# A change to a kernel

A Trainium2 kernel in Tile. Each change is traced through the code before it is run; then its result is given, and at the end why.

## The inputs

From the reference program:

~~~python
D_MODEL = 1024
BATCH = 1
SEQ = 512
DEPTH = 1
CHUNK = 64
N_META = 16
Q_BLOCK = 128
EPS = 1e-6
GLA_HEADS = 4
GLA_DK = 64
GLA_DV = 128
GLA_GATE_RANK = 16
GLA_TAU = 16.0
GLA_QK = GLA_HEADS * GLA_DK
GLA_VW = GLA_HEADS * GLA_DV
MLA_HEADS = 4
MLA_Q_RANK = 256
MLA_KV_RANK = 128
MLA_NOPE = 128
MLA_ROPE = 64
MLA_V = 128
MLA_OUT = MLA_HEADS * MLA_V
ROPE_BASE = 10000.0
D_MIX = GLA_VW + MLA_OUT
IN_WIDTHS = (GLA_QK, GLA_QK, GLA_VW, GLA_VW, GLA_GATE_RANK, MLA_Q_RANK, MLA_KV_RANK, MLA_ROPE)
D_IN = sum(IN_WIDTHS)
N_GROUPS = 8
EXPERTS_PER_GROUP = 8
N_EXPERTS = N_GROUPS * EXPERTS_PER_GROUP
TOP_K = 2
D_EXPERT = 512
MOE_BLOCK = 128
HG_HEADS = 8
HG_DK = 64
HG_DV = 64
HG_WIDTH = HG_HEADS * HG_DK
CONV_WIDTH = 512
CONV_K = 3
N_BRANCH = 2
PEER_HEADS = 8
PEER_NKEYS = 128
PEER_N = PEER_NKEYS * PEER_NKEYS
PEER_QDIM = 256
PEER_HALF = PEER_QDIM // 2
PEER_TOPK = 16
PEER_BLOCK = 128
IN_SPLITS = [HG_WIDTH] * 4 + [CONV_WIDTH] * 3 + [N_BRANCH * D_MODEL]
def setup_inputs(seed=0):
    out = dict(first_inputs(seed))
    for name, value in second_inputs(seed + 1).items():
        if name != "x":
            out[name + "_2"] = value
    return out
def setup_inputs(seed=0):
    import zlib
    import numpy as np
    out = dict(_drawn_inputs(seed))
    spreads = {}
    factors = {'mla_q_norm': 4.65,
     'mla_kv_norm': 3.791,
     'router_group_b': 11.61,
     'router_expert_b': 12.656,
     'hg_lb_logits_2': 4.142,
     'hg_out_norm_g_2': 12.171,
     'norm_final_g_2': 23.859,
     'gla_b_a': 3.236,
     'gla_out_norm': 6.238,
     'ffn_norm': 3.574,
     'norm_ffn_g_2': 10.805}
    for name, (base, spread) in spreads.items():
        noise = np.random.default_rng([zlib.crc32(name.encode()), seed]).standard_normal(out[name].shape)
        drawn = base * np.exp(spread * noise) if base else spread * noise
        out[name] = __import__('jax').numpy.asarray(drawn.astype(out[name].dtype))
    for name, factor in factors.items():
        out[name] = (out[name] * factor).astype(out[name].dtype)
    return out
~~~

## The kernel

This version passes the check below. Parts that the changes do not touch are left out, as marked.

~~~python
import math
from contextlib import ExitStack
from itertools import chain
import numpy as np
import concourse.bass as bass
import concourse.tile as tile
from concourse import mybir
from concourse._compat import with_exitstack
FT = mybir.dt.float32
FR = mybir.dt.float32r
BF = mybir.dt.bfloat16
F16 = mybir.dt.float16
# ... lines 13 to 16 left out
OP = mybir.AluOpType
AX = mybir.AxisListType
PS = bass.MemoryType.PSUM
D = 1024
T = 512
NM = 16
L = T + NM
HL = L // 2
# ... lines 25 to 27 left out
_VECS = [("mix_norm", 8), ("gla_b_a", 2), ("gla_out_norm", 4), ("mla_q_norm", 2), ("mla_kv_norm", 1),
         ("ffn_norm", 8), ("final_norm", 8), ("norm_mix_g_2", 8), ("lb0", 4), ("lb1", 4),
         ("hg_out_norm_g_2", 4), ("conv0", 4), ("conv1", 4), ("conv2", 4), ("norm_ffn_g_2", 8),
         ("norm_final_g_2", 8)]
VOFF = {}
# ... lines 33 to 37 left out
CONSTS = ["ident", "ones", "chunk_causal", "before", "blk4", "ones64"]
class K:
    pass
def _dbg(k, name, ap):
    if k.dbg is not None and name in k.dbg:
        k.nc.sync.dma_start(k.dbg[name], ap)
def split(k, pool, src, shape, tag, bufs, tags=None):
# ... lines 45 to 48 left out
    nc.scalar.activation(hi, src, AF.Copy)
    nc.vector.tensor_tensor(lo, src, hi.bitcast(FT), op=OP.subtract)
    return hi, lo
def mm3(k, outs, wh, wl, xh, xl, first=True, last=True):
    nc = k.nc
    kc = wh.shape[1]
    for c in range(kc):
        for n, (w, x) in enumerate(((wh, xh), (wh, xl), (wl, xh))):
# ... lines 57 to 59 left out
def phase_a(k):
    tc, nc, I = k.tc, k.nc, k.I
    hT = k.hT
    X0 = slice(NM, L)
    halves = (slice(0, HL), slice(HL, L))
    with ExitStack() as ctx:
        sb = ctx.enter_context(tc.tile_pool(name="a_sb", bufs=1, reuse_waits="tile"))
        wk = ctx.enter_context(tc.tile_pool(name="a_wk", bufs=2, reuse_waits="tile"))
        pools = ctx.enter_context(ExitStack())
        ps = pools.enter_context(tc.tile_pool(name="a_ps", bufs=2, reuse_waits="tile", space=PS))
        def pm(n=1, parts=128):
            if n == 1:
                t = ps.tile([128, 512], FT, name="mm", tag="mm", bufs=4)
            else:
                t = ps.tile([128, 2, 512], FT, name="uu", tag="uu", bufs=2)
            return t
        gain = lambda n, c: k.vecs[:, VOFF[n] + c:VOFF[n] + c + 1]
        xg = [sb.tile([128, 8, L], FR, name=f"xg{i}", tag="big", bufs=2) for i in range(2)]
        xh, xl = xg
        rstd = sb.tile([128, L], FT, name="rstd")
        pss = pm(2)
        rope = sb.tile([128, 2, L], FT, name="rope")
        wa2 = sb.tile([80, 256], FT, name="wa2")
        nc.scalar.dma_start(wa2[64:80], I["w_a2"])
        rmask = sb.tile([128, L], FT, name="rmask")
# ... lines 85 to 92 left out
        for c in range(8):
            g = gain("mix_norm", c)
            nc.scalar.activation(xh[:, c], hT[:, c], AF.Copy, scale=g)
            nc.vector.scalar_tensor_tensor(xl[:, c], hT[:, c], g, xh[:, c].bitcast(FT), op0=OP.mult,
                                           op1=OP.subtract)
            sq = wk.tile([128, L], FT, name="sq", tag="t528", bufs=5)
            (nc.vector if c % 4 == 3 else nc.gpsimd).tensor_tensor(sq, hT[:, c], hT[:, c], op=OP.mult)
            for i, s in enumerate(halves):
                group_sums(k, pss[:, i, :HL], c, sq[:, s])
        r2 = rstd.rearrange("p (a b) -> p a b", a=2)
        sq = wk.tile([128, L], FT, name="sums", tag="t528", bufs=5)
        nc.vector.tensor_copy(sq.rearrange("p (a b) -> p a b", a=2), pss[:, :, :HL])
        pss = pm(2)
        for i, s in enumerate(halves):
            nc.tensor.matmul(pss[:, i, :HL], k.pick.to_broadcast([128, 128]), sq[:, s], start=True, stop=True)
        nc.scalar.activation(r2, pss[:, :, :HL], AF.Sqrt, scale=1.0 / D, bias=k.eps)
        nc.vector.reciprocal(rstd, rstd)
        rcol = sb.tile([128, 5], FT, name="rcol")
        pc = pm()
        for j in range(5):
            t0 = NM + 128 * j if j < 4 else 0
            nc.tensor.transpose(pc[:, j * 16:j * 16 + 16], rstd[0:16, t0:t0 + 128], k.ident[0:16, 0:16])
        nc.vector.tensor_copy(rcol, pc[:, 0:80].rearrange("p (a b) -> p a b", b=16)[:, :, 0])
        def wunit(w, c0, M, kc=8):
            return split(k, wk, w[:, :, c0:c0 + M], [128, kc, M], f"w{kc}", 2)
        def evac(dst, p, s=None):
            if s is None:
                nc.vector.tensor_tensor(dst.rearrange("p (a b) -> p a b", a=2), p[:dst.shape[0], :, :HL],
                                        r2[:dst.shape[0]], op=OP.mult)
            else:
                nc.vector.tensor_tensor(dst, p, rstd[:, s], op=OP.mult)
        def unit528(w, c0, M, dst):
            wh, wl = wunit(w, c0, M)
# ... lines 126 to 134 stand in the diff
        nc.sync.dma_start(rope, I["rope"])
        X = sb.tile([80, L], FT, name="X")
        unit528(w, 128, 80, X)
        kv = sb.tile([128, L], FT, name="kv", tag="s2")
        unit528(w, 0, 128, kv)
        w = k.load(I["w_ink"], [128, 8, 256])
        kq = sb.tile([128, 4, L], FT, name="kq", tag="s10")
        kz, ql = kq[:, 0:2], kq[:, 2:4, :T]
        for c in range(2):
            unit528(w, 128 * c, 128, kz[:, c])
        _dbg(k, "kz", kz)
        _dbg(k, "rstd", rstd)
        b = sb.tile([128, 2, L], FT, name="b", tag="s4")
        for c in range(2):
            p = pm(2)
            for i, s in enumerate(halves):
                nc.tensor.matmul(p[:, i, :HL], wa2[64:80, 128 * c:128 * c + 128], X[64:80, s],
                                 start=True, stop=True)
            xa = wk.tile([128, L], FT, name="xa", tag="t528", bufs=5)
            e = wk.tile([128, L], FT, name="e", tag="t528", bufs=5)
            la = wk.tile([128, L], FT, name="la", tag="t528", bufs=5)
            v2 = lambda t: t.rearrange("p (a b) -> p a b", a=2)
            nc.scalar.activation(v2(xa), p[:, :, :HL], AF.Identity, bias=gain("gla_b_a", c))
            nc.scalar.activation(v2(e), p[:, :, :HL], AF.Abs, bias=gain("gla_b_a", c))
            nc.scalar.activation(e, e, AF.Exp, scale=-1.0)
            nc.scalar.activation(e, e, AF.Ln, bias=1.0)
            nc.vector.scalar_tensor_tensor(la, xa, 0.0, e, op0=OP.min, op1=OP.subtract)
            nc.vector.tensor_tensor_scan(b[:, c], rmask, la, 0.0, op0=OP.mult, op1=OP.add)
        w = k.load(I["w_inq"], [128, 8, 256])
        qz = sb.tile([128, 2, T], FT, name="qz")
        for c in range(2):
            unit512(w, 128 * c, qz[:, c])
        w = k.load(I["w_inql"], [128, 8, 256])
        for c in range(2):
            unit512(w, 128 * c, ql[:, c])
        bx = lambda c: b[:, c, X0].rearrange("p (a b) -> p a b", b=64)
        dec = sb.tile([128, 2, 8], FT, name="dec")
        ke = sb.tile([128, 2, T], FT, name="ke")
        k2 = sb.tile([128, 2, L], FT, name="k2")
        for c in range(2):
            last = bx(c)[:, :, 63:64]
            nc.scalar.activation(dec[:, c], bx(c)[:, :, 63], AF.Exp, scale=1.0 / 16)
            eb = wk.tile([128, T], FT, name="eb", tag="t528", bufs=5)
            en = wk.tile([128, T], FT, name="en", tag="t528", bufs=5)
            el = wk.tile([128, L], FT, name="el", tag="t528", bufs=5)
            nc.scalar.activation(eb, b[:, c, X0], AF.Exp, scale=1.0 / 16)
            nc.scalar.activation(en, b[:, c, X0], AF.Exp, scale=-1.0 / 16)
            nc.vector.tensor_tensor(el[:, X0].rearrange("p (a b) -> p a b", b=64),
                                    last.to_broadcast([128, 8, 64]), bx(c), op=OP.subtract)
            nc.vector.tensor_tensor(el[:, 0:NM], b[:, c, NM - 1:NM].to_broadcast([128, NM]), b[:, c, 0:NM],
                                    op=OP.subtract)
            nc.scalar.activation(el, el, AF.Exp, scale=1.0 / 16)
            nc.vector.scalar_tensor_tensor(qz[:, c], qz[:, c], 0.125, eb, op0=OP.mult, op1=OP.mult)
            nc.vector.tensor_tensor(ke[:, c], kz[:, c, X0], en, op=OP.mult)
            nc.vector.tensor_tensor(k2[:, c], kz[:, c], el, op=OP.mult)
        wv = [k.load(I["w_inv"][i], [128, 4, 512]) for i in range(2)]
        vz = sb.tile([128, 5, 512], FT, name="vz", tag="vz")
        pv = [pm() for _ in range(4)] + [pm(2)[:, 0]]
        for c in range(8):
            if c % 2 == 0:
                wh, wl = split(k, wk, wv[c // 4][:, c % 4:c % 4 + 2, :], [128, 2, 512], "w8", 2)
            for j in range(5):
                t0 = NM + 128 * j if j < 4 else 0
                for n, (x, w) in enumerate(((xh, wh), (xh, wl), (xl, wh))):
                    nc.tensor.matmul(pv[j], x[:, c, t0:t0 + 128], w[:, c % 2, :], start=c == 0 and n == 0,
                                     stop=c == 7 and n == 2)
        for j in range(5):
            pr = 128 if j < 4 else NM
            nc.scalar.activation(vz[:pr, j], pv[j][:pr], AF.Copy, scale=rcol[:pr, j:j + 1])
        def latent(z, n, cols, norm):
            kc = len(z)
            p = pm(2)
            sl = halves if cols == L else (slice(0, T),)
            for c in range(kc):
                sq = wk.tile([128, L], FT, name="sq2", tag="t528", bufs=5)
                nc.scalar.activation(sq[:, :cols], z[c], AF.Square)
                for i, s in enumerate(sl):
                    nc.tensor.matmul(p[:, i, :s.stop - s.start], k.ones, sq[:, s], start=c == 0, stop=c == kc - 1)
            rs = wk.tile([128, L], FT, name="rs", tag="t528", bufs=5)
            if cols == L:
                nc.scalar.activation(rs.rearrange("p (a b) -> p a b", a=2), p[:, :, :HL], AF.Sqrt,
                                     scale=1.0 / n, bias=k.eps)
            else:
                nc.scalar.activation(rs[:, :cols], p[:, 0], AF.Sqrt, scale=1.0 / n, bias=k.eps)
            nc.vector.reciprocal(rs[:, :cols], rs[:, :cols])
            hl = sb.tile([128, 2, kc, cols], FR, name=norm, tag="s5" if kc == 1 else "s8")
            hi, lo = hl[:, 0], hl[:, 1]
            for c in range(kc):
                y = wk.tile([128, L], FT, name="y", tag="t528", bufs=5)[:, :cols]
                nc.vector.scalar_tensor_tensor(y, z[c], gain(norm, c), rs[:, :cols], op0=OP.mult, op1=OP.mult)
# ... lines 225 to 246 stand in the diff
                    h = 2 * c + a
                    nc.tensor.matmul(at(i)[64 * a:64 * a + 64], k2t[r0:r1, j, 64 * h:64 * h + 64],
                                     vz[r0:r1, j, 128 * h:128 * h + 128], start=True, stop=True)
            nc.vector.tensor_copy(S[:, c, 0], at(0))
# ... lines 251 to 262 stand in the diff
        kn, qn = qkn[:, 0:4], qkn[:, 4:8, :T]
        vm = sb.tile([128, 5, 512], FT, name="vm", tag="s10")
        wh, wl = split(k, wk, wkv[:, :, 512:], [128, 1, 512], "w8", 2)
        for j in range(5):
            t0 = NM + 128 * j if j < 4 else 0
            p = pm()
            for n, (x, y) in enumerate(((kvh, wh), (kvh, wl), (kvl, wh))):
                nc.tensor.matmul(p, x[:, 0, t0:t0 + 128], y[:, 0], start=n == 0, stop=n == 2)
            pr = 128 if j < 4 else NM
            nc.scalar.activation(vm[:pr, j], p[:pr], AF.Copy)
        qr = sb.tile([128, 2, T], FT, name="qr", tag="s4")
        def query(u):
            wh, wl = split(k, wk, wqb[:, :, 128 * u:128 * u + 128], [128, 2, 128], "w8", 2)
            p = pm()
            mm3(k, [(p, slice(0, T))], wh, wl, qlh, qll)
            return p
        def mla_in(h):
            wh, wl = split(k, wk, wkv[:, :, 128 * h:128 * h + 128], [128, 1, 128], "w8", 2)
            p = pm(2)
            mm3(k, [(p[:, i, :HL], s) for i, s in enumerate(halves)], wh, wl, kvh, kvl)
            nc.scalar.activation(kn[:, h].rearrange("p (a b) -> p a b", a=2), p[:, :, :HL], AF.Copy)
            nc.vector.tensor_copy(qn[:, h], query(h))
            if h % 2 == 0:
                c = h // 2
                nc.vector.tensor_tensor(qr[:, c], query(4 + c), rope[:, 0, X0], op=OP.mult)
                t = wk.tile([128, T], FT, name="t", tag="t528", bufs=5)
                nc.vector.tensor_tensor(t, query(6 + c), rope[:, 1, X0], op=OP.mult)
                nc.vector.tensor_tensor(qr[:, c], qr[:, c], t, op=OP.add)
        mla_in(0)
        kr = sb.tile([128, L], FT, name="kr", tag="s2")
        t = wk.tile([128, L], FT, name="ts", tag="t528", bufs=5)
        nc.vector.tensor_copy(t[0:32], X[32:64])
        nc.vector.tensor_copy(t[32:64], X[0:32])
        nc.vector.tensor_tensor(kr[0:64], X[0:64], rope[0:64, 0], op=OP.mult)
        nc.vector.tensor_tensor(t[0:64], t[0:64], rope[0:64, 1], op=OP.mult)
# ... lines 298 to 333 stand in the diff
            rows = slice(64 * a, 64 * a + 64)
            N = NM + 128 * (j + 1)
            q = slice(128 * j, 128 * j + 128)
            p = pm(2)
            parts = [(0, 0, N)] if N <= 512 else [(0, 0, HL), (1, HL, L)]
            for n, (i, a0, a1) in enumerate(parts):
                nc.tensor.matmul(p[:, i, :a1 - a0], qn[:, h, q], kn[:, h, a0:a1], start=True, stop=False,
                                 skip_group_check=True)
                nc.tensor.matmul(p[:, i, :a1 - a0], qr[rows, c, q], kr[rows, a0:a1], start=False,
                                 stop=False, skip_group_check=True)
            i, a0, a1 = parts[-1]
            nc.tensor.matmul(p[:, i, a1 - a0 - 64:a1 - a0], mrow, nrow, start=False, stop=True,
                             skip_group_check=True)
            np_ = len(parts)
            w_ = parts[0][2]
            src = p[:, :np_, :w_]
            mx = wk.tile([128, 4], FT, name="mx", bufs=4)
            nc.vector.tensor_reduce(mx[:, 0:1], src, axis=AX.XY, op=OP.max, negate=True)
            nc.vector.tensor_scalar(mx[:, 1:2], mx[:, 0:1], scale, None, op0=OP.mult)
            P = wk.tile([128, L], FT, name="P", tag="P", bufs=3)
            Pv = P[:, :N]
            nc.scalar.activation(Pv.rearrange("p (a b) -> p a b", a=np_), src, AF.Exp, scale=scale,
                                 bias=mx[:, 1:2], accum_out=mx[:, 2:3])
            nc.vector.reciprocal(mx[:, 3:4], mx[:, 2:3])
            nc.vector.tensor_scalar(Pv, Pv, mx[:, 3:4], None, op0=OP.mult)
            return P
        def mla_out(h, j, P, po):
            pt = pm()
            pt2 = pm()
            nc.tensor.transpose(pt2[:NM, 0:128], P[:, 0:NM], k.ident)
            for kt in range(j + 1):
                nc.tensor.transpose(pt[:, 128 * kt:128 * kt + 128], P[:, NM + 128 * kt:NM + 128 * kt + 128], k.ident)
            PT = wk.tile([128, 5, 128], FT, name="PT", tag="PT", bufs=2)
            nc.scalar.activation(PT[:, 0:j + 1], pt[:, 0:128 * (j + 1)].rearrange("p (a b) -> p a b", b=128), AF.Copy)
            nc.vector.tensor_copy(PT[:NM, 4], pt2[:NM, 0:128])
            o = po[:, 128 * j:128 * j + 128]
            e = slice(128 * h, 128 * h + 128)
            for kt in range(j + 1):
                nc.tensor.matmul(o, vm[:, kt, e], PT[:, kt], start=kt == 0, stop=False, skip_group_check=True)
            nc.tensor.matmul(o, vm[:NM, 4, e], PT[:NM, 4], start=False, stop=True, skip_group_check=True)
        wo = [k.load(I["w_out"][i], [128, 2, 1024]) for i in range(2)]
        def gla_out(u):
            o = slice(128 * u, 128 * u + 128)
            wh, wl = (wk.tile([128, 4, 128], FR, name=f"wo{n}", tag=f"w8{n}", bufs=2) for n in "hl")
            for i in range(2):
                c = slice(2 * i, 2 * i + 2)
                nc.scalar.activation(wh[:, c], wo[i][:, :, o], AF.Copy)
                nc.vector.tensor_tensor(wl[:, c], wo[i][:, :, o], wh[:, c].bitcast(FT), op=OP.subtract)
            p = pm()
            mm3(k, [(p, slice(0, T))], wh, wl, gy[:, 0], gy[:, 1])
            nc.vector.tensor_tensor(hT[:, u, X0], hT[:, u, X0], p, op=OP.add)
# ... lines 385 to 396 stand in the diff
                    po = ps.tile([128, 512], FT, name="mm", tag="mm", bufs=4)
                mla_out(h, j, Ps.pop(i - ahead), po)
                if j == 3:
# ... lines 400 to 407 stand in the diff
        for c in range(4):
            if c % 2 == 0:
                w = k.load(I["w_out"][2 + c // 2], [128, 2, 1024])
            wh, wl = split(k, wk, w[:, c % 2], [128, 1024], "w8", 2)
            yh, yl = split(k, wk, Y[:, c], [128, T], "ys", 5, ("t528", "t528"))
            for u in range(8):
                o = slice(128 * u, 128 * u + 128)
                for n, (a, y) in enumerate(((wh, yh), (wh, yl), (wl, yh))):
                    nc.tensor.matmul(po[u], a[:, o], y, start=c == 0 and n == 0, stop=c == 3 and n == 2)
        for u in range(8):
            nc.vector.tensor_tensor(hT[:, u, X0], hT[:, u, X0], po[u], op=OP.add)
        _dbg(k, "h1T", hT[:, :, X0])
def group_sums(k, p, c, sq, w=None):
# ... lines 421 to 426 stand in the diff
def col_rsqrt(k, pool, v, tag, out=None):
    nc = k.nc
    tt, ts = nc.vector.tensor_tensor, nc.vector.tensor_scalar
    y, t = (pool.tile(list(v.shape), FT, name=f"{tag}{i}", bufs=1) for i in "yt")
    a = nc.scalar.activation(y, v, AF.Sqrt)
    nc.vector.reciprocal(y, y)
    tt(t, y, y, op=OP.mult)
    tt(t, t, v, op=OP.mult)
    ts(t, t, -0.5, 1.5, op0=OP.mult, op1=OP.add)
    out = y if out is None else out
    b = tt(out, y, t, op=OP.mult)
    k.behind = a.ins, b.ins
    return out
def col_rows(k, p, y):
    for j in range(T // 128):
        k.nc.tensor.matmul(p[:, 128 * j:128 * j + 128], y[:, j:j + 1].to_broadcast([128, 128]), k.ident,
                           start=True, stop=True)
def token_rstd(k, wk, ps, x, n, out, tag="sq"):
    nc = k.nc
    p = ps()
    for c in range(len(x)):
        sq = wk.tile([128, T], FT, name="sq", tag=tag, bufs=3)
        nc.scalar.activation(sq, x[c], AF.Square)
        nc.tensor.matmul(p, k.ones, sq, start=c == 0, stop=c == len(x) - 1)
    nc.scalar.activation(out, p, AF.Sqrt, scale=1.0 / n, bias=k.eps)
    nc.vector.reciprocal(out, out)
def phase_b(k):
    tc, nc, I = k.tc, k.nc, k.I
    G, E = 16, 64
    gain = lambda n, c: k.vecs[:, VOFF[n] + c:VOFF[n] + c + 1]
    hx = k.hT[:, :, NM:]
    with ExitStack() as ctx:
        sb = ctx.enter_context(tc.tile_pool(name="b_sb", bufs=1, reuse_waits="tile"))
        wk = ctx.enter_context(tc.tile_pool(name="b_wk", bufs=2, reuse_waits="tile"))
        ps = ctx.enter_context(tc.tile_pool(name="b_ps", bufs=1, reuse_waits="tile", space=PS))
        k.ring2 = (ctx.enter_context(tc.tile_pool(name="b_ring", bufs=10, reuse_waits="tile")), 10)
        def pm(tag="m", bufs=2):
            return ps.tile([128, 512], FT, name="p" + tag, tag=tag, bufs=bufs)
# ... lines 465 to 471 left out
        nc.vector.tensor_copy(onb, k.ones)
# ... lines 473 to 478 left out
        tt, ts, stt = nc.vector.tensor_tensor, nc.vector.tensor_scalar, nc.vector.scalar_tensor_tensor
        act = nc.scalar.activation
        gb = k.vecs[:, VOFF["ffn_norm"]:VOFF["ffn_norm"] + 8, None].to_broadcast([128, 8, 72])
        tt(wr, wr, gb, op=OP.mult)
        sums = pm("g", 1)
        lgp = [pm(tag) for tag in "xxoo"]
        for n, tag in enumerate(("xs", "xs", "yh", "yl")):
            sq = wk.tile([128, 2, T], FT, name="sq", tag=tag, bufs=1 + (tag == "xs"))
            for c in (2 * n, 2 * n + 1):
                act(sq[:, c % 2], hx[:, c], AF.Square)
                group_sums(k, sums, c, sq[:, c % 2])
        flat = lambda name, dt=FT: wk.tile([128, T], dt, name=name, tag="u", bufs=8)
        sq = flat("sums")
        nc.vector.tensor_copy(sq, sums)
        pt = pm("g", 1)
        group_cols(k, sq, pt)
        v = sb.tile([128, 4], FT, name="v")
        ts(v, pt[:, 0:4], 1.0 / D, EPS, op0=OP.mult, op1=OP.add)
        rstd = col_rsqrt(k, sb, v, "rs")
        u3 = [sb.tile([128, 4, D], BF, name=f"u{n}") for n in range(3)]
        def rows(c4):
            for j in range(4):
                p = pm("m") if c4 or j < 2 else pm("r", 1)
                for c in range(4):
                    nc.tensor.transpose(p[:, 128 * c:128 * c + 128], hx[:, 4 * c4 + c, 128 * j:128 * j + 128], k.ident)
                a, b, c = (u[:, j, 512 * c4:512 * c4 + 512] for u in u3)
                r = flat("r")
                act(a, p, AF.Copy)
                tt(r, p, a, op=OP.subtract)
                act(b, r, AF.Copy)
                nc.gpsimd.tensor_tensor(c, r, b, op=OP.subtract)
        rows(0)
# ... lines 511 to 514 left out
        for j in range(4):
            stt(lt[:, j], lgp[j][:, 0:72], rstd[:, j:j + 1], rb, op0=OP.mult, op1=OP.add)
# ... lines 517 to 519 left out
        bc = lambda ap, n: ap[:, :, None].to_broadcast([128, 4, n])
        t8 = sb.tile([128, 4, 8], FT, name="t8")
        io8 = iof[:, None, 0:8].to_broadcast([128, 4, 8])
        io64 = iof[:, None, 0:64].to_broadcast([128, 4, 64])
        nc.vector.tensor_reduce(col(0), gl, axis=AX.X, op=OP.max)
        tt(t8, gl, bc(col(0), 8), op=OP.is_equal)
        stt(t8, t8, -64.0, io8, op0=OP.mult, op1=OP.add)
# ... lines 527 to 533 left out
        for j in range(4):
            stt(ml[:, j].rearrange("p (a b) -> p a b", b=8), t9[:, j, :, None].to_broadcast([128, 8, 8]), NEG,
# ... lines 536 to 554 left out
        stt(place, pp[:, 0:256].rearrange("p (a b) -> p a b", a=4), 1.0, mask, op0=OP.add, op1=OP.mult)
        ts(place, place, -1.0, None, op0=OP.add)
        io32 = iof[:, None, 0:32].to_broadcast([128, 4, 32])
# ... lines 558 to 560 left out
        def gather(g, place=place, late=False):
            sg = wk.tile([128, 4, 4, 32], BF, name="sg", bufs=2)
            for j in range(4):
                behind.append(tt(sg[:, j], place[:, j, 4 * g:4 * g + 4, None].to_broadcast([128, 4, 32]), io32,
                                 op=OP.is_equal).ins)
            xs = wk.tile([128, 8, 128], FT, name="xs", bufs=2)
# ... lines 567 to 594 left out
        def experts(g, nxt, after=None, which=None, early=()):
            xs, fin = nxt
# ... lines 597 to 617 left out
            for half in range(2):
                ws = [k.load(I["expert_down"][4 * g + e, half], [128, 2, 1024], which) for e in range(4)]
                for f in range(2):
                    for n in range(2):
                        for e in range(4):
                            s = slice(32 * e, 32 * e + 32)
                            nc.tensor.matmul(pd[n][s], ht[:, 2 * half + f, s], ws[e][:, f, 512 * n:512 * n + 512],
                                             start=half == 0 and f == 0, stop=half == 1 and f == 1,
                                             skip_group_check=True)
# ... lines 627 to 692 left out
def phase_c(k):
    tc, nc, I = k.tc, k.nc, k.I
    gain = lambda n, c: k.vecs[:, VOFF[n] + c:VOFF[n] + c + 1]
    tt, ts, stt = nc.vector.tensor_tensor, nc.vector.tensor_scalar, nc.vector.scalar_tensor_tensor
    act = nc.scalar.activation
    hx = k.hT[:, :, NM:]
    with ExitStack() as ctx:
        sb = ctx.enter_context(tc.tile_pool(name="c_sb", bufs=1, reuse_waits="tile"))
        wk = ctx.enter_context(tc.tile_pool(name="c_wk", bufs=2, reuse_waits="tile"))
        ps = ctx.enter_context(tc.tile_pool(name="c_ps", bufs=1, reuse_waits="tile", space=PS))
        k.ring2 = (ctx.enter_context(tc.tile_pool(name="c_ring", bufs=2, reuse_waits="tile")), 2)
        hg = ctx.enter_context(ExitStack())
        hp = hg.enter_context(tc.tile_pool(name="c_hg", bufs=2, reuse_waits="tile"))
        def pm(tag="m", bufs=4):
            return ps.tile([128, 512], FT, name="p" + tag, tag=tag, bufs=4)
        def tmp(name, shape=(128, T), dt=FT):
            return wk.tile(list(shape), dt, name=name, tag="t", bufs=5)
# ... lines 710 to 714 left out
        sums = [pm("h") for _ in range(2)]
        for c in range(8):
            act(xh[:, c], hx[:, c], AF.Copy, scale=gg[:, 1, c:c + 1])
            stt(xl[:, c], hx[:, c], gg[:, 1, c:c + 1], xh[:, c].bitcast(FT), op0=OP.mult, op1=OP.subtract)
            sq = tmp("sq")
# ... lines 720 to 727 left out
        rc = sb.tile([128, 3, 4], FT, name="rc")
# ... lines 729 to 762 left out
        def unit(name, i):
            if i % 2 == 0 or (name, i // 2) not in pieces:
                pieces[name, i // 2] = k.load(I["w2_" + name][i // 2], [128, 8, 256])
# ... lines 766 to 771 left out
            mm3(k, [(p, slice(0, T))], wh, wl, xh, xl)
# ... lines 773 to 775 left out
        for c in range(8):
            if c % 4 == 0:
                w = k.load(I["w2_v"][c // 4], [128, 4, 512])
            if c % 2 == 0:
                wh, wl = split(k, wk, w[:, c % 4:c % 4 + 2], [128, 2, 512], "w8", 2)
            for j in range(4):
                s = slice(128 * j, 128 * j + 128)
                for n, (x, y) in enumerate(((xh, wh), (xh, wl), (xl, wh))):
                    nc.tensor.matmul(pv[j], x[:, c, s], y[:, c % 2], start=c == 0 and n == 0, stop=c == 7 and n == 2)
        for j in range(4):
            act(v[:, j], pv[j], AF.Copy, scale=rc[:, 2, j:j + 1])
        ya = sb.tile([128, 4, T], FT, name="ya")
        yb = sb.tile([128, 4, T], FT, name="yb")
        def hg_in(i):
            z = {}
            p = unit("hf", i)
            f = tmp("f")
# ... lines 793 to 803 left out
            act(z["q"], z["q"], AF.Silu)
# ... lines 805 to 807 left out
            act(z["g"], z["g"], AF.Silu)
            return z
        def conv(i):
            p = unit("cc", i)
            a = tmp("cc")
            act(a, p, AF.Copy)
# ... lines 814 to 817 left out
            ts(y, a, gain("conv2", i), None, op0=OP.mult)
            stt(y[:, 1:], a[:, :T - 1], gain("conv1", i), y[:, 1:], op0=OP.mult, op1=OP.add)
            stt(y[:, 2:], a[:, :T - 2], gain("conv0", i), y[:, 2:], op0=OP.mult, op1=OP.add)
# ... lines 821 to 829 left out
        def hg_core(i, z):
# ... lines 831 to 834 left out
            k2 = hp.tile([128, T], FT, name="k2", bufs=1)
            tt(c64(k2), last.to_broadcast([128, 8, 64]), c64(b), op=OP.subtract)
            act(k2, k2, AF.Exp)
            tt(k2, kk, k2, op=OP.mult)
# ... lines 839 to 842 left out
            for j in range(4):
                nc.tensor.transpose(p[:, 128 * j:128 * j + 128], k2[:, 128 * j:128 * j + 128], k.ident)
            k2t = hp.tile([128, 4, 128], FT, name="k2t", bufs=1)
            act(k2t, p.rearrange("p (a b) -> p a b", a=4), AF.Copy)
            S = hp.tile([128, 8, 128], FT, name="S", bufs=1)
            nc.gpsimd.memset(S, 0.0)
            pz = [pm("h", 4), pm("h", 4)]
            cols = slice(128 * i, 128 * i + 128)
            for c in (0, 2, 4, 6, 1, 3, 5):
                r = slice(64 * (c % 2), 64 * (c % 2) + 64)
                nc.tensor.matmul(pz[c % 2][:, c // 2 * 128:c // 2 * 128 + 128], k2t[r, c // 2], v[r, c // 2, cols],
                                 start=True, stop=True)
            for c in range(7):
                for a in range(2):
                    r = slice(64 * a, 64 * a + 64)
                    pc = pz[c % 2][r, c // 2 * 128 + 64 * a:c // 2 * 128 + 64 * a + 64]
                    if c == 0:
                        nc.vector.tensor_copy(S[r, 1, r], pc)
                    else:
                        stt(S[r, c + 1, r], S[r, c, r], dec[r, c:c + 1], pc, op0=OP.mult, op1=OP.add)
            def scores(n, kx, m, t0, d=None):
                w = lambda t: t.rearrange("p (x y) -> p x y", y=2 * m)[:, :, t0:t0 + m]
                qx = qxs[n % 2]
                for a in range(2):
                    r = slice(64 * a, 64 * a + 64)
# ... lines 868 to 873 left out
                for j in range(4):
                    s = slice(128 * j, 128 * j + 128)
                    nc.tensor.matmul(p[:, s], kx[:, s], qx[:, :, 64 * j:64 * j + 64], start=True, stop=True)
                g = lambda t: t.rearrange("p (x y) -> p x y", y=m)
                nc.vector.copy_predicated(acc.rearrange("p g (x y) -> p g x y", y=2 * m)[:, :, :, t0:t0 + m],
                                          g(lm[:, n])[:, None].to_broadcast([128, 8, 64 // m, m]),
                                          p.rearrange("p (g x y) -> p g x y", g=8, y=m))
            scores(0, kk, 1, 0)
            for n, m in enumerate(LEVELS):
                w = lambda t: t.rearrange("p (a b) -> p a b", b=2 * m)
                bb, kx = w(b), kxs[n % 2]
                ref = (bb[:, :, 1:2] if m == 1 else bb[:, :, m - 1:m]).to_broadcast([128, T // (2 * m), m])
                d = hp.tile([128, T], FT, name="d")
                tt(w(d)[:, :, 0:m], ref, bb[:, :, 0:m], op=OP.subtract)
                if m == 1:
                    act(w(d)[:, :, 0:m], w(d)[:, :, 0:m], AF.Exp)
                    nc.gpsimd.tensor_copy(w(kx)[:, :, 1:2], w(kk)[:, :, 1:2])
                else:
                    tt(w(d)[:, :, m:], bb[:, :, m:], ref, op=OP.subtract)
                    act(d, d, AF.Exp)
                tt(w(kx)[:, :, 0:m], w(kk)[:, :, 0:m], w(d)[:, :, 0:m], op=OP.mult)
                scores(n + 1, kx, m, m, None if m == 1 else d)
            po = pm("h", 4)
            for j in range(4):
                for a in range(2):
                    nc.tensor.matmul(po[64 * a:64 * a + 64, 128 * j:128 * j + 128],
                                     v[:, j, 128 * i + 64 * a:128 * i + 64 * a + 64], acc[:, 2 * j + a], start=True,
                                     stop=False, skip_group_check=True)
                for c in (2 * j, 2 * j + 1):
                    if c:
                        s = slice(64 * c, 64 * c + 64)
                        nc.tensor.matmul(po[:, s], S[:, c], qe[:, s], start=False, stop=True, skip_group_check=True)
# ... lines 906 to 917 stand in the diff
            hg_core(i, z)
            conv(i)
            z = zn
        _dbg(k, "yaT", ya)
        _dbg(k, "ybT", yb)
        hg.close()
        mp = ctx.enter_context(tc.tile_pool(name="c_mp", bufs=1, reuse_waits="tile"))
        ah, al, bh, bl = (mp.tile([128, 4, T], FR, name=n) for n in ("ah", "al", "bh", "bl"))
        m = mp.tile([128, 8, T], FT, name="m")
        for y, h, l in ((ya, ah, al), (yb, bh, bl)):
            for i in range(4):
                act(h[:, i], y[:, i], AF.Copy)
                tt(l[:, i], y[:, i], h[:, i].bitcast(FT), op=OP.subtract)
        def branch(name, u, h, l):
            if u % 4 == 0:
                pieces[name] = k.load(I["w2_" + name][u // 4], [128, 4, 512])
# ... lines 934 to 936 left out
            mm3(k, [(p, slice(0, T))], wh, wl, h, l)
            return p
        for u in range(8):
            ga, gb = tmp("ga"), tmp("gb")
# ... lines 941 to 946 left out
        _dbg(k, "mT", m)
        mh, ml = [sb.tile([128, 8, T], FR, name=f"m{i}", tag="big", bufs=2) for i in range(2)]
        for u in range(8):
            act(mh[:, u], m[:, u], AF.Copy)
            tt(ml[:, u], m[:, u], mh[:, u].bitcast(FT), op=OP.subtract)
        sums = pm("h")
        act(k.rcol[:, 1, 0:1], k.eps, AF.Sqrt)
        for u in range(8):
            if u % 2 == 0:
                w = k.load(I["w2_out"][u // 2], [128, 8, 256])
# ... lines 957 to 959 left out
            mm3(k, [(p, slice(0, T))], wh, wl, mh, ml)
            tt(hx[:, u], hx[:, u], p, op=OP.add)
            sq = tmp("sq")
            act(sq, hx[:, u], AF.Square)
            group_sums(k, sums, u, sq)
        sq = tmp("sums")
        nc.vector.tensor_copy(sq, sums)
        pt = pm("h")
        group_cols(k, sq, pt)
# ... lines 969 to 971 left out
    _dbg(k, "x3T", hx)
def phase_d(k):
    tc, nc, I = k.tc, k.nc, k.I
    gain = lambda n, c: k.vecs[:, VOFF[n] + c:VOFF[n] + c + 1]
    tt, ts, stt = nc.vector.tensor_tensor, nc.vector.tensor_scalar, nc.vector.scalar_tensor_tensor
    act = nc.scalar.activation
    hx = k.hT[:, :, NM:]
    NJ, JG, TB, ND, NB = 128, 4, 32, 384, 3
    NG = ND // TB
    JS, G0, U0, RT, PE_ = 72, 16, 30, 2, 122
    with ExitStack() as ctx:
        dr = ctx.enter_context(tc.tile_pool(name="d_dram", bufs=1, space=bass.MemoryType.DRAM))
        sb = ctx.enter_context(tc.tile_pool(name="d_sb", bufs=1, reuse_waits="tile"))
        wk = ctx.enter_context(tc.tile_pool(name="d_wk", bufs=2, reuse_waits="tile"))
# ... lines 986 to 988 left out
        ps = early.enter_context(tc.tile_pool(name="d_ps", bufs=1, reuse_waits="tile", space=PS))
        def pm(tag="a", bufs=3):
            return (pg if tag == "g" else ps).tile([128, 512], FT, name="p" + tag, tag=tag, bufs=bufs)
        def tmp(name, n=T):
            return wk.tile([128, T], FT, name=name, tag="t", bufs=5)[:, :n]
# ... lines 994 to 1009 left out
        col_rows(k, rstd, k.rstd)
        xh, xl = [sb.tile([128, 8, T], FR, name=f"xg{i}") for i in range(2)]
        ht = sb.tile([128, D], FT, name="ht")
        xs = []
        for c4 in range(2):
            p = pm("o")
            for c in range(4 * c4, 4 * c4 + 4):
                u = tmp("u")
                with tc.issue_after(xs[c - 2] if c > 1 else k.behind[1]):
                    stt(u, hx[:, c], gain("norm_ffn_g_2", c), rstd, op0=OP.mult, op1=OP.mult)
                act(xh[:, c], u, AF.Copy)
                xs.append(tt(xl[:, c], u, xh[:, c].bitcast(FT), op=OP.subtract).ins)
                nc.tensor.transpose(p[:, 128 * (c % 4):128 * (c % 4) + 128], u[:, ND:], k.ident)
            act(ht[:, 512 * c4:512 * c4 + 512], p, AF.Copy)
# ... lines 1024 to 1026 left out
        def u_chunk(j, dst):
            if j % 2 == 0:
                pieces["u"] = k.load(I["peer_u"][j // 2], [128, 2, 1024])
# ... lines 1030 to 1034 left out
            mm3(k, [(p[:, :ND], slice(0, ND))], wh, wl, xh, xl)
            act(dst, p[:, :ND], AF.Gelu)
# ... lines 1037 to 1046 left out
        def first(h):
            w = k.load(I["peer_wq"][h], [128, 8, 256])
            for side in range(2):
                with tc.issue_after(k.behind[0]), tc.issue_after(k.behind[1] if h + side == 0 else xs[7 - 3 * (h == 0)]):
                    wh, wl = split(k, wk, w[:, :, 128 * side:128 * side + 128], [128, 8, 128], "w8", 3)
                p = pm()
                mm3(k, [(p, slice(0, T))], wh, wl, xh, xl)
                q = tmp("q")
                act(q, p, AF.Copy)
                p = pm("o")
                for j in range(4):
                    o = slice(128 * j, 128 * j + 128)
# ... lines 1059 to 1124 left out
        def gates():
            for tb in range(NG):
                gs = ep.tile([128, NJ, TB], FT, name="gs", tag="gs", bufs=2)
                for t8 in range(TB // 8):
                    t0 = tb * TB + 8 * t8
# ... lines 1130 to 1147 left out
        def residual(po, j, alone=False):
# ... lines 1149 to 1152 left out
            r = sb.tile([128, D], FT, name="rows", bufs=4)
# ... lines 1154 to 1168 left out
        def gathered_v():
            acc = sb.tile([128, D], FT, name="acc")
            po = [pm("g", 2) for _ in range(2)]
# ... lines 1172 to 1207 left out
        po = ctx.enter_context(tc.tile_pool(name="d_po", bufs=1, reuse_waits="tile", space=PS))
# ... lines 1209 to 1227 left out
        def add(steps):
            for t, n, wh, wl, vh, vl in steps:
                o = slice(128 * t, 128 * t + 128)
                for a, b in ((wh, vh), (wh, vl), (wl, vh)):
                    for i in range(2):
                        nc.tensor.matmul(out[t][i], a[:, o], b[:, 512 * i:512 * i + 512],
                                         start=n == 0 and a is wh and b is vh, stop=n == NJ - 1 and a is wl,
                                         skip_group_check=True)
# ... lines 1236 to 1265 left out
            y = sb.tile([128, D], FT, name="rows", bufs=4)
# ... lines 1267 to 1277 left out
def body(ctx, tc, I, out, dbg=None, phases="abcd"):
    nc = tc.nc
    k = K()
    k.tc, k.nc, k.I, k.out, k.dbg = tc, nc, I, out, dbg
    cp = ctx.enter_context(tc.tile_pool(name="consts", bufs=1))
    rg = ctx.enter_context(tc.tile_pool(name="ring", bufs=RING))
    k.ring2, k.nload = (None, 0), 0
    def load(src, shape, which=None):
        three = len(src.shape) == 3
        pool, n2 = k.ring2
        k.nload += 1
        pool = rg if which == 1 or which is None and k.nload % (RING + n2) >= n2 else pool
        t = pool.tile([128, 2048], FT, name="w", tag="w")
        n = math.prod(shape[1:])
        v = t[:, :n]
        v3 = v.rearrange("p (a b) -> p a b", a=shape[1]) if len(shape) == 3 else v
        nc.sync.dma_start(v3 if three else v, src)
        return v3
    k.load = load
# ... lines 1297 to 1303 left out
    k.ident, k.ones, k.cmask, k.before, blk4, k.ones64 = (cst[:, i] for i in range(len(CONSTS)))
    k.blk4, k.pick = blk4[:, 0:4], blk4[:, 4:5]
    k.rcol = cp.tile([128, 2, 4], FT, name="rcol")
    k.eps = cp.tile([128, 1], FT, name="eps")
# ... lines 1308 to 1324 left out
def layout(inp):
# ... lines 1326 to 1351 left out
    q, kk, v, r, al, ql, kvl, kr = np.split(w, np.cumsum([256, 256, 512, 512, 16, 256, 128]), axis=1)
# ... lines 1353 to 1397 left out
    arrays, I = {}, {}
    for n, a in layout(inputs).items():
        arrays["in_" + n] = a
        I[n] = nc.dram_tensor("in_" + n, a.shape, mybir.dt.from_np(a.dtype), kind="ExternalInput").ap()
# ... lines 1402 to 1406 left out
~~~

## The check

Each version is built for the chip and then run in the instruction-level simulator with its race detector on. The run must end, and the outputs must be finite and agree with the reference within bounds. A version can fail by a data race, a semaphore race, a deadlock, NaN or inf, wrong values, a read of memory that it has not written, or a refusal by the build. The simulator fills memory that was never written with NaN and refuses most reads of bytes that still belong to an earlier tile. Tile gives a tile its slot at its first write; tiles of one tag take their slots in the order in which the code first writes them, while other ready work may be reordered; a deadlock over slots is found when the kernel is built. The race detector takes semaphore waits and drains, with what follows from them, as order. Queue order serves between TensorE's matmuls and transposes, except in the row-tile case below; on another engine it does not order a compute instruction's write after an earlier compute instruction's read, whatever the distance. It also counts as data races, when nothing orders them, two engines on one PSUM bank and 32-partition quadrant, reads included; two matmuls from different row tiles of one tiling mode into one bank and quadrant; and two Pool instructions in which different Q7 cores both read or both write the same 16 partitions, the cores being counted from each operand's start partition. A wait on an engine's compute instruction covers its earlier compute instructions. Most reads of SBUF or PSUM bytes last written under another tensor's name are refused, padding included.

## Change 1, to the kernel above

~~~diff
--- before.py
+++ after.py
@@ -126,9 +126,9 @@
             p = pm(2)
             mm3(k, [(p[:M, i, :HL], s) for i, s in enumerate(halves)], wh, wl, xh, xl)
             evac(dst, p)
-        def unit512(w, c0, dst):
+        def unit512(w, c0, dst, uu=False):
             wh, wl = wunit(w, c0, 128)
-            p = pm()
+            p = pm(2)[:, 0] if uu else pm()
             mm3(k, [(p, X0)], wh, wl, xh, xl)
             evac(dst, p, X0)
         w = k.load(I["w_in0"], [128, 8, 208])
@@ -225,22 +225,26 @@
                 nc.scalar.activation(hi[:, c], y, AF.Copy)
                 nc.vector.tensor_tensor(lo[:, c], y, hi[:, c].bitcast(FT), op=OP.subtract)
             return hi, lo
-        kvh, kvl = latent([kv], 128, L, "mla_kv_norm")
-        qlh, qll = latent([ql[:, 0], ql[:, 1]], 256, T, "mla_q_norm")
-        _dbg(k, "qlh", qlh.bitcast(FT))
-        _dbg(k, "qll", qll.bitcast(FT))
+        sr = sb.tile([128, 4, T], FT, name="sr")
+        def r_gate(u):
+            if u % 2 == 0:
+                rw[0] = k.load(I["w_inr"][u // 2], [128, 8, 256])
+            unit512(rw[0], 128 * (u % 2), sr[:, u], True)
+            nc.scalar.activation(sr[:, u], sr[:, u], AF.Silu)
+        rw = [None]
         k2t = sb.tile([128, 5, 256], FT, name="k2t")
-        for j in range(5):
-            t0, n = (NM + 128 * j, 128) if j < 4 else (0, NM)
-            p = pm()
-            for c in range(2):
-                nc.tensor.transpose(p[:n, 128 * c:128 * c + 128], k2[:, c, t0:t0 + n], k.ident)
-            nc.vector.tensor_copy(k2t[:n, j], p[:n, 0:256])
+        def turned():
+            for j in range(5):
+                t0, n = (NM + 128 * j, 128) if j < 4 else (0, NM)
+                p = pm()
+                for c in range(2):
+                    nc.tensor.transpose(p[:n, 128 * c:128 * c + 128], k2[:, c, t0:t0 + n], k.ident)
+                nc.vector.tensor_copy(k2t[:n, j], p[:n, 0:256])
         S = sb.tile([128, 2, 8, 128], FT, name="S")
-        p0 = pm()
-        for c in range(2):
+        def state(c):
+            p0 = pm()
             pz = [pm(), pm()]
-            at = lambda i: p0[:, 128 * c:128 * c + 128] if i == 0 else pz[(i - 1) % 2][:, (i - 1) // 2 * 128:][:, :128]
+            at = lambda i: p0[:, 0:128] if i == 0 else pz[(i - 1) % 2][:, (i - 1) // 2 * 128:][:, :128]
             for i in (0, 1, 3, 5, 7, 2, 4, 6):
                 r0, r1, j = (0, NM, 4) if i == 0 else (64 * ((i - 1) % 2), 64 * ((i - 1) % 2) + 64, (i - 1) // 2)
                 for a in range(2):
@@ -251,12 +255,46 @@
             for i in range(1, 8):
                 nc.vector.scalar_tensor_tensor(S[:, c, i], S[:, c, i - 1], dec[:, c, i - 1:i], at(i),
                                                op0=OP.mult, op1=OP.add)
-        sr = sb.tile([128, 4, T], FT, name="sr")
-        for i in range(2):
-            w = k.load(I["w_inr"][i], [128, 8, 256])
-            for c in range(2):
-                unit512(w, 128 * c, sr[:, 2 * i + c])
-                nc.scalar.activation(sr[:, 2 * i + c], sr[:, 2 * i + c], AF.Silu)
+        def gla(h):
+            c, a = h // 2, h % 2
+            rows = slice(64 * a, 64 * a + 64)
+            p = pm()
+            for j in range(4):
+                s = slice(128 * j, 128 * j + 128)
+                nc.tensor.matmul(p[:, s], ke[rows, c, s], qz[rows, c, s], start=True, stop=True)
+            att = wk.tile([128, 4, 128], FT, name="att", tag="t528", bufs=5)
+            nc.vector.tensor_tensor(att, p.rearrange("p (a b) -> p a b", a=4),
+                                    k.cmask[:, None, :].to_broadcast([128, 4, 128]), op=OP.mult)
+            po = pm()
+            for j in range(4):
+                nc.tensor.matmul(po[:, 128 * j:128 * j + 128], vz[:, j, 128 * h:128 * h + 128], att[:, j],
+                                 start=True, stop=False, skip_group_check=True)
+                for i in range(2):
+                    s = slice(128 * j + 64 * i, 128 * j + 64 * i + 64)
+                    nc.tensor.matmul(po[:, s], S[rows, c, 2 * j + i], qz[rows, c, s], start=False, stop=True,
+                                     skip_group_check=True)
+            sq = wk.tile([128, T], FT, name="sqo", tag="t528", bufs=5)
+            nc.scalar.activation(sq, po, AF.Square)
+            col_sums(k, p, [sq])
+            rc = wk.tile([128, 4], FT, name="rc", bufs=2)
+            nc.scalar.activation(rc, p[:, 0:4], AF.Sqrt, scale=1.0 / 128, bias=k.eps)
+            nc.vector.reciprocal(rc, rc)
+            col_rows(k, p, rc)
+            y = sr[:, h]
+            nc.vector.scalar_tensor_tensor(y, y, gain("gla_out_norm", h), p, op0=OP.mult, op1=OP.mult)
+            nc.vector.tensor_tensor(y, y, po, op=OP.mult)
+        kvh, kvl = latent([kv], 128, L, "mla_kv_norm")
+        turned()
+        r_gate(0)
+        qlh, qll = latent([ql[:, 0], ql[:, 1]], 256, T, "mla_q_norm")
+        state(0)
+        r_gate(1)
+        state(1)
+        gla(0)
+        r_gate(2)
+        gla(1)
+        r_gate(3)
+        gla(2)
         wkv = k.load(I["w_kvb"], [128, 1, 1024])
         wqb = k.load(I["w_qb"], [128, 2, 1024])
         qkn = sb.tile([128, 8, L], FT, name="qkn", tag="big", bufs=2)
@@ -298,36 +336,12 @@
         nc.vector.tensor_tensor(kr[0:64], kr[0:64], t[0:64], op=OP.add)
         nc.vector.tensor_copy(kr[64:128], kr[0:64])
         gy = sb.tile([128, 2, 4, T], FR, name="gy", tag="big", bufs=2)
-        def gla(h):
-            c, a = h // 2, h % 2
-            rows = slice(64 * a, 64 * a + 64)
-            p = pm()
-            for j in range(4):
-                s = slice(128 * j, 128 * j + 128)
-                nc.tensor.matmul(p[:, s], ke[rows, c, s], qz[rows, c, s], start=True, stop=True)
-            att = wk.tile([128, 4, 128], FT, name="att", tag="t528", bufs=5)
-            nc.vector.tensor_tensor(att, p.rearrange("p (a b) -> p a b", a=4),
-                                    k.cmask[:, None, :].to_broadcast([128, 4, 128]), op=OP.mult)
-            po = pm()
-            for j in range(4):
-                nc.tensor.matmul(po[:, 128 * j:128 * j + 128], vz[:, j, 128 * h:128 * h + 128], att[:, j],
-                                 start=True, stop=False, skip_group_check=True)
-                for i in range(2):
-                    s = slice(128 * j + 64 * i, 128 * j + 64 * i + 64)
-                    nc.tensor.matmul(po[:, s], S[rows, c, 2 * j + i], qz[rows, c, s], start=False, stop=True,
-                                     skip_group_check=True)
-            sq = wk.tile([128, T], FT, name="sqo", tag="t528", bufs=5)
-            nc.scalar.activation(sq, po, AF.Square)
-            p2 = pm()
-            nc.tensor.matmul(p2, k.ones, sq, start=True, stop=True)
-            rs = wk.tile([128, T], FT, name="rso", tag="t528", bufs=5)
-            nc.scalar.activation(rs, p2, AF.Sqrt, scale=1.0 / 128, bias=k.eps)
-            nc.vector.reciprocal(rs, rs)
-            y = wk.tile([128, T], FT, name="yo", tag="t528", bufs=5)
-            nc.vector.tensor_tensor(y, po, rs, op=OP.mult)
-            nc.vector.scalar_tensor_tensor(y, y, gain("gla_out_norm", h), sr[:, h], op0=OP.mult, op1=OP.mult)
-            nc.scalar.activation(gy[:, 0, h], y, AF.Copy)
-            nc.vector.tensor_tensor(gy[:, 1, h], y, gy[:, 0, h].bitcast(FT), op=OP.subtract)
+        def gla_split(h):
+            nc.scalar.activation(gy[:, 0, h], sr[:, h], AF.Copy)
+            nc.vector.tensor_tensor(gy[:, 1, h], sr[:, h], gy[:, 0, h].bitcast(FT), op=OP.subtract)
+        gla_split(0)
+        gla_split(1)
+        gla_split(2)
         scale = 192.0 ** -0.5
         def mla_scores(h, j):
             a, c = h % 2, h // 2
@@ -385,12 +399,15 @@
         Y = sb.tile([128, 4, T], FT, name="Y", tag="vz")
         steps = [(h, j) for h in range(4) for j in range(4)]
         ahead, Ps = 1, {}
-        GA, GO = [0, 1, 2, 3], [5, 6, 8, 9, 11, 12, 14, 15]
+        GA, GO = {1: 3}, [2, 4, 6, 8, 10, 12, 14, 15]
         for i in range(len(steps) + ahead):
             if i < len(steps):
                 Ps[i] = mla_scores(*steps[i])
                 if i in GA:
-                    gla(GA.index(i))
+                    gla(GA[i])
+                    gla_split(GA[i])
+            if i in GO:
+                gla_out(GO.index(i))
             if i >= ahead:
                 h, j = steps[i - ahead]
                 if j == 0:
@@ -400,8 +417,6 @@
                     nc.scalar.activation(Y[:, h], po, AF.Copy)
                 if h < 3 and j == 0:
                     mla_in(h + 1)
-                if i in GO:
-                    gla_out(GO.index(i))
         pools.close()
         ps8 = ctx.enter_context(tc.tile_pool(name="a_ps8", bufs=1, reuse_waits="tile", space=PS))
         po = [ps8.tile([128, 512], FT, name=f"po{u}") for u in range(8)]
@@ -421,6 +436,10 @@
     g = 32 * (c % 4)
     w = k.ones[:, 0:32] if w is None else w.to_broadcast([128, 32])
     k.nc.tensor.matmul(p[g:g + 32], w, sq, start=c < 4, stop=c >= 4, skip_group_check=True)
+def col_sums(k, out, xs, t0s=(0, 128, 256, 384)):
+    for j, t0 in enumerate(t0s):
+        for c, x in enumerate(xs):
+            k.nc.tensor.matmul(out[:, j:j + 1], x[:, t0:t0 + 128], k.ones[:, 0:1], start=c == 0, stop=c == len(xs) - 1)
 def group_cols(k, s, out):
     for j in range(T // 128):
         k.nc.tensor.matmul(out[:, j:j + 1], s[:, 128 * j:128 * j + 128], k.pick, start=True, stop=True)
@@ -906,12 +925,23 @@
             sq = tmp("sq2")
             act(sq, po, AF.Square, scale=0.125)
             p2 = pm("h", 4)
-            nc.tensor.matmul(p2, k.ones64, sq, start=True, stop=True)
-            rs = tmp("rs2")
-            act(rs, p2, AF.Sqrt, scale=1.0 / 64, bias=k.eps)
+            for j in range(4):
+                for a in range(2):
+                    r = slice(64 * a, 64 * a + 64)
+                    nc.tensor.matmul(p2[:, 4 * a + j:4 * a + j + 1], sq[r, 128 * j:128 * j + 128], k.ones[r, 0:1],
+                                     start=True, stop=True)
+            rs = wk.tile([128, 8], FT, name="rs2", bufs=2)
+            act(rs, p2[:, 0:8], AF.Sqrt, scale=1.0 / 64, bias=k.eps)
             nc.vector.reciprocal(rs, rs)
-            stt(rs, po, 0.125, rs, op0=OP.mult, op1=OP.mult)
-            stt(ya[:, i], rs, gain("hg_out_norm_g_2", i), z["g"], op0=OP.mult, op1=OP.mult)
+            p2 = pm("h", 4)
+            for j in range(4):
+                for a in range(2):
+                    nc.tensor.matmul(p2[64 * a:64 * a + 64, 128 * j:128 * j + 128],
+                                     rs[:, 4 * a + j:4 * a + j + 1].to_broadcast([128, 64]), k.ident,
+                                     start=True, stop=True)
+            y = ya[:, i]
+            stt(y, z["g"], gain("hg_out_norm_g_2", i), p2, op0=OP.mult, op1=OP.mult)
+            stt(y, po, 0.125, y, op0=OP.mult, op1=OP.mult)
         z = hg_in(0)
         for i in range(4):
             zn = hg_in(i + 1) if i < 3 else None
~~~

### Trace

1. The hunks in order.
- `unit512` gains `uu`: PSUM from tag "uu" (`pm(2)[:, 0]`) instead of "mm".
- `sr` is declared earlier; `r_gate`, `turned` and `state(c)` become functions; `p0` is now one "mm" tile per `c`.
- `gla` moves up, reuses `p` for `col_sums` and `col_rows`, adds `rc` [128, 4], and writes its result into `sr[:, h]`. New call order: latent, turned, r_gate, state, gla(0..2), all ahead of `qkn`.
- The old `gla` goes; `gla_split` writes `gy` from `sr`.
- `GA = {1: 3}`, new `GO`; `gla_out` moves ahead of `mla_out`.
- The old `gla_out` call goes.
- `col_sums` is added.
- `hg_core`: the `k.ones64` matmul becomes eight column matmuls into `p2` (tag "h"), then `rs` [128, 8], eight broadcast matmuls into a second `p2`, and two `stt` into `ya`.

2. `r_gate`. `rw = [None]` is bound before the first call. u = 0 and 2 load `w_inr[0]` and `w_inr[1]`; u = 1 and 3 use columns 128:256 of the same piece, matching `sr[:, 2 * i + c]`. No other `k.load` stands between r_gate(0) and r_gate(3), so no ring slot waits on an unread weight. `pm(2)[:, 0]` is 512 fp32 columns, one bank. Each "uu" tile, in `latent` and in `r_gate`, is read before the next is written, so two slots suffice.

3. Tag "big", two slots, held by `xh` and `xl`. Does a new tile wait on a reader placed after it? The last reader is `r_gate(3)`, which precedes `qkn` and `gy`. `gla_split(0)` writes `gy` after that, and nothing in `r_gate(3)` depends on `gy`. No cycle forms.

4. `state(c)`, tag "mm", four slots. Three tiles are live: `p0`, `pz[0]`, `pz[1]`. For i = 0 the operands are rows 0:16, into `p0`. For i = 1, 3, 5, 7, (i−1)%2 = 0: rows 0:64, into `pz[0]` at columns 0, 128, 256, 384. For i = 2, 4, 6: rows 64:128, into `pz[1]`. Each row tile has a PSUM tile of its own. state(1) takes the fourth slot, then waits only on VectorE reads of state(0), which need nothing later.

5. `gla(h)`. h = 0 reads `sr[:, 0]` (r_gate(0)) and `S[0:64, 0]` (state(0)); h = 1 reads `sr[:, 1]`; h = 2 reads `sr[:, 2]` and `S[0:64, 1]`, both written earlier; h = 3 runs after r_gate(3). `col_sums` writes `p[:, j:j + 1]` with stationary `sq[:, t0:t0 + 128]` and moving `k.ones[:, 0:1]`, all 128 rows: per-token sums over the 128 value channels. Do these collide with the 64-row score matmuls in the same bank? `sq` comes from `po`, `po` from `att`, and `att` from a VectorE read that waits on those matmuls, so semaphores order them. `col_rows` follows `reciprocal(rc, rc)`, which follows the ScalarE read of `p[:, 0:4]`. It rewrites all 512 columns with `start=True`, so p[m, 128j+n] = rc[n, j]. The product gate × gain × rstd × `po` equals the old one. Each VectorE line has one PSUM input, `p` then `po`. The `po` matmuls mix 128-row and 64-row operands, which are different tiling modes, and only one row range occurs per head.

6. The loop, tag "mm". At i = 0 there are scores only ("uu"). At i = 1, `gla(3)` takes and frees two tiles, `gla_split(3)` writes the last head of `gy`, then `po` opens and `mla_out` takes `pt` and `pt2`; each `query` tile is read at once. At i = 2, `gla_out(0)` reads `gy[:, 0]` and `gy[:, 1]`, all four heads written by then; live are `po`, `p`, `pt`, `pt2`, four at most. At i = 8, `gla_out(3)` runs before `mla_out(1, 3)` closes `po`. i = 14 and 15 give u = 6 and 7, so all eight u are covered. `Y` (tag "vz") is first written at i = 4, after the last read of `vz` in `gla(3)` at i = 1.

7. SBUF: `rc` adds 16 bytes of data per slot, `rs2` 32. `sr` is first written earlier but keeps its size. The pool totals cannot be formed from the printed lines.

8. `hg_core`, first new block:
`nc.tensor.matmul(p2[:, 4 * a + j:4 * a + j + 1], sq[r, 128 * j:128 * j + 128], k.ones[r, 0:1], start=True, stop=True)` with `r = slice(64 * a, 64 * a + 64)`.
- j = 0, a = 0: operands on partitions 0:64, output `p2[0:128, 0]`.
- j = 0, a = 1: operands on partitions 64:128, output `p2[0:128, 4]`.
- j = 2: columns 2 and 6. j = 3: columns 3 and 7.

Both operands start on the same partition and the stationary is [64, 128], so each matmul is legal. The Trainium skill, "TensorE: Matmul & The Clock Gate", states that the row tile follows from the operands' start partition. So a = 0 and a = 1 are different row tiles of one 64-row tiling mode. `p2` is one [128, 512] fp32 tile, one bank, and both write all four quadrants.

9. Does anything order a = 1 after a = 0? Both read `sq`, written by one `act(sq, po, AF.Square, scale=0.125)`, and the constant `k.ones`; one wait ahead of the first matmul serves all eight. Their columns are disjoint and no other engine touches `p2` until `act(rs, p2[:, 0:8], ...)`. Between the two lies queue order alone. The Trainium skill, "PSUM — Partial Sum Buffer", states that different row tiles must not write one bank together, that software has to synchronise them, and that at one or two columns per matmul the sums come out silently wrong. The check excludes queue order across row tiles. The neighbouring state matmuls avoid this through `pz[c % 2]`, one tile per row range; the new block has no such split. The pair at i = 0, j = 0 is an unordered bank conflict.

10. The rest of the hunk. The second block uses a [128, 64] broadcast stationary with `k.ident`, all 128 rows, into partitions 0:64 and 64:128: column tiles on disjoint quadrants, which may share a bank. Values: p2[64a+m, 128j+n] = rs[n, 4a+j], the per-head factor, with the 0.125 kept in both places. Tag "h": when the second `p2` is written, `pz` has been read, so `po` and two `p2` fit four slots. `rc` and `rs2` differ from the printed tags of their pools.

11. Weighing. The phase A changes close on slots, first writes and values (steps 2 to 6), and no printed operand invites a refusal by the build. The fault of step 9 holds on every schedule, since no semaphore separates the two row tiles. The forecast is a data race on the first `p2` bank in `hg_core(0)`, reported in phase C.

Verdict before the run: it fails with a data race (chance of passing: 6 in 100).

### Result

The version failed with a data race.

~~~text
PsumBankConflict: PSUM bank conflict (core 0): PE WRITE(ph_13229) and the earlier PE WRITE(ph_13229) both use PSUM bank 0, partitions 0-31, and nothing orders them: the earlier instruction is PE instruction #6680 and engine PE is only synchronized with PE instructions through #6674. PSUM collision: two Tensor Engine matmuls from different row tiles (stationary operands at SBUF partitions 0 and 64, tiling mode 64x128) write the same PSUM bank quadrant (partitions 0-127 and 0-127) without ordering. The PE array runs different row tiles of one tiling mode concurrently; on trn2 this is NRT error 1004 (PSUM_COLLISION) at 4 or more fp32 columns per matmul and silently wrong sums at 1-2 columns.
Prior Instruction I-13230 :  PE Matmult wait:S[Activation_49]>=628 out=[dt.float32@ph_13229_set:[[512, 128], [1, 1]]] in=[dt.float32@cst_68_set+128:[[768, 64], [1, 1]], dt.float32@sq2_13227_set:[[512, 64], [1, 128]]] start_tensor_calc=True stop_tensor_calc=True tile_size=(64, 128) tile_position=(0, 0) 
Current Instruction I-13231 :  PE Matmult out=[dt.float32@ph_13229_set+4:[[512, 128], [1, 1]]] in=[dt.float32@cst_68_set+49280:[[768, 64], [1, 1]], dt.float32@sq2_13227_set+32768:[[512, 64], [1, 128]]] start_tensor_calc=True stop_tensor_calc=True tile_size=(64, 128) tile_position=(64, 0) 
~~~

## Trying a fix

Step 9 found it: `ph_13229` is the first `p2`; I-13230 (PE #6680, column 0) and I-13231 (offset +4, column 4) are its i = 0, j = 0 pair, `tile_position` (0, 0) and (64, 0), with PE synchronised only through #6674. Full-row matmuls remove both row tiles.

~~~diff
--- before.py
+++ after.py
@@ -927,8 +927,6 @@
             p2 = pm("h", 4)
             for j in range(4):
-                for a in range(2):
-                    r = slice(64 * a, 64 * a + 64)
-                    nc.tensor.matmul(p2[:, 4 * a + j:4 * a + j + 1], sq[r, 128 * j:128 * j + 128], k.ones[r, 0:1],
-                                     start=True, stop=True)
+                nc.tensor.matmul(p2[:, 2 * j:2 * j + 2], sq[:, 128 * j:128 * j + 128],
+                                 k.ones64.rearrange("p (a b) -> p a b", a=2)[:, :, 0], start=True, stop=True)
             rs = wk.tile([128, 8], FT, name="rs2", bufs=2)
             act(rs, p2[:, 0:8], AF.Sqrt, scale=1.0 / 64, bias=k.eps)
@@ -938,5 +936,5 @@
                 for a in range(2):
                     nc.tensor.matmul(p2[64 * a:64 * a + 64, 128 * j:128 * j + 128],
-                                     rs[:, 4 * a + j:4 * a + j + 1].to_broadcast([128, 64]), k.ident,
+                                     rs[:, 2 * j + a:2 * j + a + 1].to_broadcast([128, 64]), k.ident,
                                      start=True, stop=True)
             y = ya[:, i]
~~~

Four matmuls now contract all 128 partitions, so queue order serves in this bank. The removed `k.ones64` line implies a block-diagonal constant: its columns 0 and 64 give the two head sums, in columns 2j and 2j + 1, and the broadcast reads 2j + a. No tile or PSUM slot is added. Small risks are the strided moving operand, that inference about the constant, and a later fault that the race hid; passing is likely. Chance of passing: 88 in 100.

The patched version passed the check.

The message names one pair, and every 64-row pair of that block had the same fault. The passing run confirms that these row tiles were the only fault the check finds and that the inferred contents of `k.ones64`, which stand in left-out lines, give agreeing values; the patched version was not run on a chip. The patch cures the fault: one row tile is left in that block, with no added wait. The column sums stay; the split by 64-row slices is given up.

## Why change 1 failed

The rule comes from the message and from the Trainium skill, "PSUM — Partial Sum Buffer": different row tiles of one tiling mode may not write one bank and quadrant unless software orders them. Before the change, one 128-row matmul against `k.ones64` filled `p2`, so no second row tile existed. A chip would meet the fault too (not run): with one column per matmul, page and message both give silently wrong sums.

The trace in hindsight. The forecast was right. Steps 8 and 9 decided it, down to the pair at j = 0 and its columns. Step 7 could not form the pool totals; the build succeeded, so the pools fit.

To carry over. When a change splits a matmul's contraction into partition ranges such as 0:64 and 64:128, check whether the pieces are different row tiles of one tiling mode that write the same PSUM bank and quadrant with only queue order between them; disjoint columns of one bank do not separate different row tiles.
